# A change to a kernel

A Trainium2 kernel in Tile. Each change is traced through the code before it is run; then its result is given, and at the end why.

## The reference

~~~python
import numpy as np
def setup_inputs():
    m, k, n = 4096, 4096, 4096
    return {
        "a": np.random.randn(m, k).astype(np.float32),
        "b": np.random.randn(k, n).astype(np.float32),
        "alpha": np.float32(0.01),
    }
def reference(a: np.ndarray, b: np.ndarray, alpha: np.float32) -> np.ndarray:
    x = np.matmul(a, b)
    return np.where(x > 0, x, alpha * x)
import numpy as _np_drawn
_drawn = setup_inputs
def setup_inputs():
    _np_drawn.random.seed(242238721)
    return _drawn()
~~~

## The kernel

This version passes the check below. Parts that the changes do not touch are left out, as marked.

~~~python
from contextlib import ExitStack
import concourse.bass as bass
import concourse.tile as tile
from concourse import mybir
from concourse._compat import with_exitstack
from concourse.masks import make_identity
P = 128
DT = mybir.dt.float16
BF16 = mybir.dt.bfloat16
FP32 = mybir.dt.float32
U32 = mybir.dt.uint32
SQUARE = mybir.ActivationFunctionType.Square
I32 = mybir.dt.int32
ADD = mybir.AluOpType.add
SUB = mybir.AluOpType.subtract
# ... lines 16 to 22 left out
KC = 8
KW = KC * P
KU = 4
RUNS = [2, 1]
NT = 512
MT = 4
RM = MT * P
TURNS = [[0], [0, 1], [1, 2, 3], [2, 3]]
# ... lines 31 to 36 stand in the diff
@with_exitstack
def kernel_body(
    ctx: ExitStack,
    tc: tile.TileContext,
    a: bass.AP,
    b: bass.AP,
    alpha,
    out: bass.AP,
):
    nc = tc.nc
    M, K = a.shape
# ... lines 48 to 50 left out
    G = M // (2 * RM)
    J = N // (2 * NT)
    small_pool = ctx.enter_context(tc.tile_pool(name="small", bufs=1))
    a_pool = ctx.enter_context(tc.tile_pool(name="ablk", bufs=2))
    x_pool = ctx.enter_context(tc.tile_pool(name="x", bufs=3))
    b_pool = ctx.enter_context(tc.tile_pool(name="bblk", bufs=2))
    a16_pool = ctx.enter_context(tc.tile_pool(name="a16", bufs=3))
    c_pool = ctx.enter_context(tc.tile_pool(name="c", bufs=2))
    dram_pool = ctx.enter_context(tc.tile_pool(name="kept", bufs=1, space=bass.MemoryType.DRAM))
# ... lines 60 to 72 left out
    half = per * P // 2
# ... lines 74 to 79 left out
    for _ in range(11):
        nc.tensor.matmul(wp, w[:, :P], w, start=True, stop=True)
    at = {}
    bt = {}
    def new_a(g, h, u):
        if (g, h, u) not in at:
            tag = f"a{h + 1}{u // 2 + 1}"
            at[g, h, u] = a_pool.tile([P, KC // 2, RM, 2], DT, name=tag, tag=tag)
        return at[g, h, u]
    def new_b(j, u, nt):
        if (j, u, nt) not in bt:
            tag = f"b{u // 2 + 1}{nt + 1}"
            bt[j, u, nt] = b_pool.tile([P, KC, NT], DT, name=tag, tag=tag)
        return bt[j, u, nt]
    def load_a(row, k0, kw, tiles, to, dt=DT):
# ... lines 95 to 115 left out
    def pieces_a(g, h, u, urgent=False):
# ... lines 117 to 126 left out
        pieces = [piece(mt, tiles, r) for mt in range(0, MT, tiles) for r in range(RUNS[u])]
# ... lines 128 to 144 left out
    def b_rows(j, u, c, wide, nt=None, whole=False):
# ... lines 146 to 155 left out
    def a_cols(t, c, mt, is_plain=False):
        rows = slice(mt * P, (mt + 1) * P)
        return plain(t)[:, c, rows] if is_plain else t[:, c // 2, rows, c % 2]
    def new_bank(i):
        return psum_pool.tile([P, NT], FP32, name="ps", tag=f"ps{i}")
# ... lines 161 to 164 left out
    class Measure:
        def __init__(self, which, parts, pairs, room=None):
            self.which, self.parts, self.pairs, self.room = which, parts, pairs, room
            self.held = []
        def place(self, n):
            if self.room is not None:
                return self.room[n] if isinstance(self.room, list) else self.room[:, n]
            return a16_pool.tile([P, 2048], BF16, name="sq", tag="a16")
        def square(self, n):
            to = self.place(n)
            nc.scalar.activation(to, self.parts[n], SQUARE)
            self.held.append(to)
        def begin(self):
            for n in range(3):
                self.square(n)
        def end(self):
            total, *more = self.held
            nc.vector.tensor_add(total, total, more[0])
            self.square(3)
            nc.vector.tensor_add(total, total, more[1])
            nc.vector.tensor_add(total, total, self.held[3])
            fold(self.which, total, self.place(2), self.pairs)
    def fold(which, total, turned, pairs, weight=1.0):
# ... lines 188 to 204 left out
    class MeasureFirst(Measure):
        def end(self):
            for pairs, n in ((False, 0), (True, 2)):
                if n:
                    self.square(3)
                total = self.held[n]
                nc.vector.tensor_add(total, total, self.held[n + 1])
                fold(self.which, total, self.held[n + 1], pairs, 2.0)
    def halves(t):
        t = t.rearrange("p x y -> p (x y)") if len(t.shape) == 3 else t.rearrange("p c m e -> p (c m e)")
        return [t[:, :2048], t[:, 2048:]]
# ... lines 216 to 229 left out
    for i, (_, h, u, _, _) in enumerate(steps):
        made = pieces_a(0, h, u, i == 1) if i else []
        more = []
        if u not in seen:
            more = [lambda u=u, c=c, nt=nt: load_b(0, u, c, 2, nt)
# ... lines 235 to 241 left out
    part = {}
# ... lines 243 to 245 left out
    def spill(t, h, mt, banks):
        for nt in range(2):
            kept = part[h][:, mt, nt * NT:(nt + 1) * NT]
# ... lines 249 to 255 left out
    def leave_first(h, mt):
        kept = part[h][:, mt, :]
# ... lines 258 to 283 left out
    def turn_a(i, r, tiles):
        k = slice(r * rw, (r + 1) * rw)
        shared = r and tiles == 1
# ... lines 287 to 301 left out
        to = plain(a0)[:, r * per:(r + 1) * per, first * P:(i + tiles) * P]
        turned = turned.rearrange("p c t m -> p c (t m)")
        copy = nc.vector.tensor_copy if r else nc.scalar.copy
        copy(to, turned)
    def round_b(i):
        for nt, copy in ((0, nc.scalar.copy), (1, nc.vector.tensor_copy)):
# ... lines 308 to 310 left out
    late = []
    banks = {}
    open_bank = {"late": False}
    def mm0(mt, c, nt, stop=False):
# ... lines 315 to 324 left out
        for nt in range(2):
# ... lines 326 to 328 left out
        return next(m for m in range(len(order) - n) if order[n + 1 + m][0] == "b")
# ... lines 330 to 352 left out
    room = x_pool.tile([P, 4, KC // 2 * RM], BF16, name="room", tag="x")
    part[0] = x_pool.tile([P, MT, 2 * NT], FP32, name="part", tag="x")
    for fetch in fetches[1]:
        fetch()
    for nt in range(2):
        for mt, c in waiting:
            mm0(mt, c, nt, stop=c == KC - 1)
    turns[1][0](0, 1)
    for mt in range(MT):
# ... lines 362 to 368 left out
    c_rooms = [c_pool.tile([P, 2048], BF16, name="sq", tag=f"c{n % 2}") for n in range(4)]
    first_columns = [
        Measure(1, halves(bt[0, 0, nt]) + halves(bt[0, 1, nt]), False, places)
        for nt, places in enumerate((room, c_rooms))]
    for i in range(1, len(steps)):
        t, h, u, first, last = steps[i]
        head = 0 if not new[i] else KC // 2 if last else KC
# ... lines 376 to 379 left out
            head = KC // RUNS[u]
            groups = [([(mt, c) for mt in range(MT) for c in range(head)], None)]
        groups += [([(mt, c) for c in range(head, KC)], mt if last else None) for mt in range(MT)]
        following = turns[i + 1] if i + 1 < len(steps) else []
        where = [0, 3] if len(following) < 4 else range(4)
        if i > 1 and i + 1 < len(steps):
# ... lines 386 to 391 stand in the diff
        t, h, u, first, last = steps[i]
        if first:
            banks = {(mt, nt): new_bank(2 * mt + nt) for mt in range(MT) for nt in range(2)}
            if h not in part:
                part[h] = x_pool.tile([P, MT, 2 * NT], FP32, name="part", tag="x")
        for g, (todo, leaves) in enumerate(groups):
            for mt, c in todo:
                for nt in range(2):
                    mm(banks[mt, nt], h, u, mt, nt, c, first and c == 0, last and c == KC - 1)
            if i == 5 and g > 1:
                spill(t, h, leaves, banks)
            for piece, turn in enumerate(following):
                if where[piece] == g:
                    turn()
            if leaves is not None and (i != 5 or g == 1):
                spill(t, h, leaves, banks)
            if leaves is not None and t and i != 5:
                leave_first(h, leaves)
        if i == 3:
            for m in first_columns:
                m.begin()
# ... lines 413 to 428 stand in the diff
    def fetch_b(i, quads, ks):
        if i >= len(regions):
            return
# ... lines 432 to 439 stand in the diff
        half = u // 2
        t = b_pool.tile([P, KC, NT], DT, name="b", tag=f"b{half + 1}{nt + 1}")
# ... lines 442 to 449 stand in the diff
            nc.sync.dma_start(t.rearrange("p c n -> p (c n)"), kept_half[j][u - 2, nt])
        else:
            for c in range(0, KC, 4):
                nc.gpsimd.dma_start(t[:, c:c + 4, :], b_rows(j, u, c, 4, nt, g > 0))
            if j == CACHED:
                wide = KC // (RUNS + [1, 1])[u]
                for c in range(0, KC, wide):
                    nc.sync.dma_start(rows_of(kept[nt], u, c, wide, False), t[:, c:c + wide, :])
    have_b = {(0, u, nt): bt[1, u, nt] for u in range(2) for nt in range(2)}
    s = {}
    whole_s = {}
    first_a = at[0, 0, 0]
# ... lines 462 to 473 left out
    def new_s(g, name):
        t = whole_s[g, name] = x_pool.tile([P, 2, KC // 2, RM, 2], DT, name=name, tag="x")
        for k in range(2):
            s[g, name, k] = t[:, k]
        return t
# ... lines 479 to 492 left out
    def operand(g, name, k):
        if name[0] == "s":
            return s[g, name, k]
        return at[g, int(name[1]) - 1, 2 * (int(name[2]) - 1) + k]
# ... lines 497 to 518 left out
    def judge(line):
        ends = small_pool.tile([P, 3, 2], FP32, name="ends")
# ... lines 521 to 527 left out
        most, least, total, ok, more = (
            small_pool.tile([1, 2], FP32, name=name) for name in ("most", "least", "total", "ok", "more"))
        for t, n, op in ((most, 0, MAX), (least, 1, MIN), (total, 2, ADD)):
            nc.vector.tensor_reduce(t, by[:, n], axis=X, op=op)
        nc.vector.tensor_scalar(more, least, EVEN, None, op0=MULT)
        nc.vector.tensor_tensor(ok, most, more, LE)
        for t, limit, op in ((most, GREATEST, LE), (least, LEAST, GE), (total, 1e30, LE)):
            nc.vector.tensor_scalar(more, t, limit, None, op0=op)
            nc.vector.tensor_tensor(ok, ok, more, MULT)
        good = small_pool.tile([1, 1], I32, name="good")
        nc.vector.tensor_tensor(good, ok[:, :1], ok[:, 1:], MULT)
        yield good
# ... lines 540 to 546 stand in the diff
        (3, 0): (B22, [], None, None), (3, 3): (B22, [], None, None),
    }
    PRODUCTS = [("a11", 0, 0), ("a12", 1, 0), ("s2", 0, 0), ("s3", 0, 1), ("s1", 0, 0), ("a22", 1, 0), ("s4", 1, 1)]
# ... lines 550 to 557 stand in the diff
    def a_quarter(t):
        return t.rearrange("p (c m e) -> p c m e", m=HALF, e=2)
    def b_quarter(t):
        return t.rearrange("p (c n) -> p c n", n=HALF)
    def quarters_of_b(i, half, nt):
        return {(k, n): have_b[i, 2 * half + k, nt][:, :, n * HALF:(n + 1) * HALF]
                for k in range(2) for n in range(2)}
    def quarters_of_a(g, name):
        return {(h, k): operand(g, name, k)[:, :, h * HALF:(h + 1) * HALF, :] for h in range(2) for k in range(2)}
    def t3_of_b(y):
        nc.vector.tensor_tensor(y[0, 1], y[1, 1], y[0, 1], SUB)
    def sums_of_b(y, to, some=(2, 4, 1)):
        tt = nc.vector.tensor_tensor
        f = lambda n: b_quarter(to[n])
        if 2 in some:
            tt(f(2), y[0, 1], y[0, 0], ADD)
        if 4 in some:
            tt(f(4), y[1, 0], f(2), SUB)
        if 1 in some:
            tt(f(1), y[1, 1], f(2), SUB)
    def sums_of_a(g, name, room, some=(1, 2, 3, 4), made=None):
        x = {key: q.rearrange("p c m e -> p c (m e)") for key, q in quarters_of_a(g, name).items()}
        made = {} if made is None else made
        def make(n, x0, x1, op):
            if n not in some:
                return
            made[n] = room(n)
            f = lambda t: made[t].rearrange("p (c m) -> p c m", m=2 * HALF) if isinstance(t, int) else x[t]
            nc.vector.tensor_tensor(f(n), f(x0), f(x1), op)
            nc.sync.dma_start(kept_q[name][n - 1], made[n])
        make(1, (1, 0), (1, 1), ADD)
        make(2, 1, (0, 0), SUB)
        make(3, (0, 0), (1, 0), SUB)
        make(4, (0, 1), 2, SUB)
# ... lines 592 to 602 left out
    def sums_of_s3(g, some, room=None):
        x = {key: by_chunk(q) for key, q in quarters_of_a(g, "s3").items()}
        rooms = s3_rooms(g)
        sx = {n: by_chunk(room) for n, room in rooms.items()}
# ... lines 607 to 616 left out
    def load_sums(name, to, which, queue=nc.sync):
        for n in which:
            queue.dma_start(to[n], kept_q[name][n - 1])
    def quarter_product(xq, yq, to, first=False, by_row=False, banks=1):
        order = [(c, m) for c in range(KC) for m in range(2)]
        if by_row:
            order = [(c, m) for m in range(2) for c in range(KC)]
        for c, m in order:
            rows = slice(m * P, (m + 1) * P)
            nc.tensor.matmul(
                to[m], xq[:, c // 2, rows, c % 2], yq[:, c, :],
                start=first and c == 0 and m < banks, stop=c == KC - 1, skip_group_check=True,
            )
    def into(bank):
        return [bank[:, m * HALF:(m + 1) * HALF] for m in range(2)]
    def pair(bank):
        return bank.rearrange("p (m n) -> p m n", m=2)
    def new_a16(_=None):
        return a16_pool.tile([P, QUARTER], DT, name="q16", tag="a16")
    def load_s2(g, k, later=False):
        t = s[g, "s2", k]
        if later:
            nc.vector.memset(t[:, 0, :1, :1], 0.0)
        nc.sync.dma_start(t.rearrange("p c m e -> p (c m e)"), kept_s2[k])
    def keep_s2(g):
        for k in range(2):
            nc.sync.dma_start(kept_s2[k], s[g, "s2", k].rearrange("p c m e -> p (c m e)"))
    def next_a(g, h, half):
# ... lines 645 to 670 stand in the diff
            for mt, k, c in order:
                t = operand(g, name, k)
                nc.tensor.matmul(
                    banks[mt], a_cols(t, c, mt, t is first_a), B(half, nt, k)[:, c, :],
                    start=first and (k, c) == todo[0], stop=(k, c) == todo[-1], skip_group_check=not first,
                )
# ... lines 677 to 687 stand in the diff
            x = quarters_of_a(g, "s3")
            one, other, third, fourth = banks
            t = lambda n: b_quarter(tq[n])
            block = lambda r, n: pairs[r][:, :, n * HALF:(n + 1) * HALF]
            quarter_product(x[0, 1], b[1, 0], into(fourth), True)
            quarter_product(x[0, 0], b[0, 0], into(one), True)
            nc.scalar.copy(block(0, 0), pair(one))
            quarter_product(x[1, 1], t(4), into(third), True)
            nc.scalar.copy(block(1, 0), pair(third))
            quarter_product(sx[2], t(2), into(one))
            nc.scalar.copy(block(0, 1), pair(one))
# ... lines 699 to 704 left out
        def fourth_by_seeds(banks, tq, sx, sq, late, pairs):
            b = quarters_of_b(i, 0, 1)
            x = quarters_of_a(g, "s3")
            chain, shared, one, other = banks
# ... lines 709 to 721 left out
            nc.scalar.copy(one, chain)
            nc.scalar.copy(block(1, 1), pair(chain))
            quarter_product(sx[4], b[1, 1], into(other))
            nc.scalar.copy(block(0, 1), pair(other))
            sq[4] = sq["room"] = late
            load_sums("a22", sq, (4,))
            quarter_product(x[1, 1], t(4), into(one))
            nc.scalar.copy(block(1, 0), pair(one))
            return [(block(r, 1), pair(shared)) for r in (1, 0)]
        def fifth_in_quarters(y, banks, tq, sx, pairs, between):
            b = quarters_of_b(i, 0, 0)
# ... lines 733 to 754 stand in the diff
            quarter_product(a_quarter(sx[1]), t(1), into(shared), True)
            room = copied(1, 0, shared)
            next(between)
            for r in (0, 1):
# ... lines 759 to 764 stand in the diff
        def sixth_in_quarters(pairs, banks, v_pairs, v, y, tq, sq):
            b = quarters_of_b(i, 1, 0)
            x = quarters_of_a(g, "a22")
            chain, shared, one, other = banks
            t = lambda n: b_quarter(tq[n])
            sx = lambda n: a_quarter(sq[n])
            next_t, next_s = {}, {}
            y7 = quarters_of_b(i, 1, 1)
            def more(r, n, t):
                block = pairs[r][:, :, n * HALF:(n + 1) * HALF]
                nc.vector.tensor_add(block, pair(t), block)
            def following(n, room=None):
                next_s[n] = new_a16() if room is None else room
# ... lines 778 to 784 stand in the diff
            leave(v_pairs, 1, 1)
            quarter_product(sx(2), t(2), into(chain))
            nc.scalar.copy(other, chain)
            following(2)
            sums_of_b(y7, next_t, (2,))
            quarter_product(x[0, 1], b[1, 0], into(one))
            more(0, 0, one)
            for r in (0, 1):
                more(r, 1, shared)
            next_t[4] = tq[2]
            if not final:
                sums_of_b(y7, next_t, (4,))
            quarter_product(sx(3), b[0, 1], into(chain))
            nc.scalar.copy(one, chain)
            more(1, 1, chain)
            following(1, sq.get("last"))
            quarter_product(sx(4), b[1, 1], into(other))
            more(0, 1, other)
            following(3, sq.get("room"))
            quarter_product(x[1, 1], t(4), into(one))
            more(1, 0, one)
# ... lines 806 to 835 stand in the diff
            x = quarters_of_a(g, "s4")
            t = lambda n: b_quarter(tq[n])
# ... lines 838 to 844 stand in the diff
            quarter_product(x[0, 0], b[0, 0], ones, True, banks=2)
# ... lines 846 to 855 stand in the diff
                nc.scalar.copy(part(kept[m], 1), ones[m])
# ... lines 857 to 865 stand in the diff
            for m in range(2):
# ... lines 867 to 875 stand in the diff
            for to, bank in zip(acc, banks):
                nc.vector.tensor_add(to, bank, to)
        def add_v():
            for to, more in zip(u2_pairs, v_pairs):
                f = lambda t: t.rearrange("p m n -> p (m n)")
                nc.vector.tensor_add(f(to), f(to), f(more))
        def leave(pairs, h, nt, some=(0, 1)):
            for r, t in enumerate(pairs):
# ... lines 884 to 900 left out
        def fetch_a(h, half, n):
            if n == 0:
                coming["rows", h, half] = small_pool.tile([P, 16], FP32, name="rows", tag=f"rows{half}")
            coming[h, half][n][0]()
        def square_a(h, half, n):
            square_rows(coming[h, half][n][1].held[0], n, coming["rows", h, half])
            if n == MT - 1:
                rows_made.append(coming["rows", h, half])
        def turn_a_in(h, half, n):
            coming[h, half][n][1]()
            square_a(h, half, n)
        def bring_a(h, half, some=range(MT)):
            if turning:
# ... lines 914 to 965 stand in the diff
            next(judged)
# ... lines 967 to 976 stand in the diff
            b_sum(B(1, 0, ks[0]), B(1, 0, ks[0]), B(0, 0, ks[0]), SUB)
            t3_of_b(quarters_of_b(i, 0, 1))
            bring_a(0, 0, [1, 2])
        u1_pairs, _ = keep(z, side)
        leave(u1_pairs, 0, 0)
        if g:
            bring_a(0, 0, [3])
        if in_fourth:
            for k in ks:
                b_sum(B(1, 0, k), B(1, 0, k), B(0, 0, k), SUB)
        if final:
# ... lines 988 to 990 left out
        if i == 0:
            sum_a(g, "s4")
        for k in [] if in_fourth else ks[1:] if turning and g else ks:
            b_sum(B(1, 0, k), B(1, 0, k), B(0, 0, k), SUB)
        if turning and g:
            for n in range(3):
                fetch_a(0, 1, n)
        if first_of_group and g:
            keep_x21(g, "s4")
# ... lines 1000 to 1006 stand in the diff
        if late_ones:
            late_ones[0].begin()
# ... lines 1009 to 1015 stand in the diff
            tq, sx4 = {2: t[:, 0], 4: t[:, 1], 1: t[:, 2]}, t[:, 3]
            sums_of_b(quarters_of_b(i, 0, 1), tq, (2, 4, 1))
# ... lines 1018 to 1024 stand in the diff
                if len(halves_of) == 1:
                    b_sum(to, x1, to, SUB)
                else:
                    nc.vector.tensor_tensor(to, x1, to, SUB)
# ... lines 1029 to 1037 stand in the diff
            sq = {4: t[:, 3]}
# ... lines 1039 to 1045 stand in the diff
            else:
# ... lines 1047 to 1086 stand in the diff
            parts = fourth_by_seeds(z, tq, {**s3_rooms(g), 4: a_quarter(late)}, sq, late, v_pairs)
            for to, bank in parts:
                nc.vector.tensor_add(to, bank, to)
            add_v()
            tq = t6
            sums_of_b(y6, tq, (4,))
        elif turning and g:
            v_pairs, v, parts = fourth_in_quarters(z, tq, {**s3_rooms(g), 4: a_quarter(sx4)})
            if turning:
                for n in range(3):
                    turn_a_in(0, 1, n)
            for n, (to, bank) in enumerate(parts):
                nc.vector.tensor_add(to, bank, to)
# ... lines 1100 to 1106 stand in the diff
            product(3, z, True)
            v_pairs, v = keep(z, side)
        if in_quarters and first_of_group:
            tq = {2: t[:, 0], 1: t[:, 1], 4: t[:, 2]}
        fetch_b(i + 1, [(0, 1)], (1, 0) if in_fourth else (0, 1) if turning and g else ks)
        if turning:
            new_s(g + 1, "s2")
# ... lines 1114 to 1121 left out
            load_x21(g, "s4")
        for m in late_ones[1:]:
            m.begin()
            m.end()
        if in_quarters and first_of_group:
            t3_of_b(quarters_of_b(i, 1, 0))
            sums_of_b(quarters_of_b(i, 1, 0), tq)
            t3_of_b(quarters_of_b(i, 1, 1))
            add_v()
        if not in_fourth:
            product(4, y, False)
# ... lines 1133 to 1139 stand in the diff
            leave(v_pairs, 1, 1)
        if turning:
            for n in range(1, MT):
                turn_a_in(1, 0, n)
            note_rows(1)
        if fifth:
            fifth = measure(i + 1, *fifth)
            fifth.begin()
            fifth.end()
        if not in_fourth:
            fetch_b(i + 1, [(0, 0)], ks)
# ... lines 1151 to 1164 left out
        if sixth:
            sixth = measure(i + sixth[0], *sixth)
            sixth.begin()
            sixth.end()
        if turning:
            note_rows()
            fetch_a(1, 1, 3)
            coming[1, 1][3][1]()
            for name in ("s1", "s2"):
                sum_a(g + 1, name)
# ... lines 1175 to 1188 stand in the diff
            fetch_b(i + 1, [(1, 1)], ks)
            kept_c, _ = keep(y, side)
            if turning:
                square_a(1, 1, 3)
            leave(kept_c, 0, 1)
        side = 1 - side
    back = dram_pool.tile([MT, P, NT], FP32, name="back")
    about_to_leave = 2 * regions[-1][0], 2 * regions[-1][1] + 1
    with tc.If(even == 0):
        for m in range(M // RM):
# ... lines 1199 to 1207 left out
            for n in range(N // NT):
                banks = [new_bank(n % 2 * 4 + mt) for mt in range(MT)]
# ... lines 1210 to 1229 left out
    for to, t in last:
# ... lines 1231 to 1259 left out
~~~

## The check

Each version is built for the chip and then run in the instruction-level simulator with its race detector on. The run must end, and the outputs must be finite and agree with the reference within bounds. A version can fail by a data race, a semaphore race, a deadlock, NaN or inf, wrong values, a read of memory that it has not written, or a refusal by the build. The simulator fills memory that was never written with NaN and refuses most reads of bytes that still belong to an earlier tile. Tile gives a tile its slot at its first write; tiles of one tag take their slots in the order in which the code first writes them, while other ready work may be reordered; a deadlock over slots is found when the kernel is built.

## Change 1, to the kernel above

~~~diff
--- before.py
+++ after.py
@@ -31,6 +31,7 @@
 CACHED = 2
 LAST = 1
 OTHERS = (0, 3)
+KEPT_T = {CACHED: 1, 0: 2, 3: 2}
 EVEN = 4.0
 GREATEST = 1e7
 LEAST = 1.0
@@ -386,6 +387,7 @@
             for fetch in fetches[i + 1]:
                 fetch()
         if i == 5:
+            first_measure.end()
             for u, nt in ((u, nt) for u in range(2) for nt in range(2)):
                 for c in range(0, KC, 4):
                     load_b(1, u, c, 4, nt)
@@ -413,16 +415,19 @@
         if i == 4:
             for m in first_columns:
                 m.end()
+            first_measure = Measure(0, halves(at[0, 1, 0]) + halves(at[0, 1, 1]), True, room)
+            first_measure.begin()
         if i == 5:
             for mt in range(MT):
                 leave_first(h, mt)
         if i == 5:
-            first_measure = Measure(0, halves(at[0, 1, 0]) + halves(at[0, 1, 1]), True, room)
-            first_measure.begin()
+            last_columns = Measure(1, halves(bt[0, 2, 0]) + halves(bt[0, 3, 0]), False, c_rooms)
+            last_columns.begin()
         if i == 6:
-            first_measure.end()
+            last_columns.end()
     kept = dram_pool.tile([2, KU * KW, NT], DT, name="kept")
-    kept_t = {name: dram_pool.tile([2, P, KC * NT], DT, name=f"kept_{name}") for name in ("t3", "t2")}
+    kept_t = {(name, j): dram_pool.tile([2, P, KC * NT], DT, name=f"kept_{name}_{j}")
+              for name in ("t3", "t2") for j in KEPT_T}
     kept_half = {j: dram_pool.tile([2, 2, P, KC * NT], DT, name=f"kept_half{j}") for j in (LAST, *OTHERS)}
     regions = [(0, j) for j in range(1, J)]
     regions += [(g, j) for g in range(1, G) for j in ([2, 0, 3, 1] if g < G - 1 else [2, 0, 1, 3])]
@@ -432,8 +437,8 @@
         for half, nt in quads:
             for k in ks:
                 fetch_unit(i, 2 * half + k, nt)
-    def move_t(name, t, k, out, queue=nc.sync):
-        ends = kept_t[name][k], t.rearrange("p c n -> p (c n)")
+    def move_t(name, j, t, k, out, queue=nc.sync):
+        ends = kept_t[name, j][k], t.rearrange("p c n -> p (c n)")
         queue.dma_start(*(ends if out else ends[::-1]))
     def fetch_unit(i, u, nt, later=False):
         g, j = regions[i]
@@ -442,8 +447,8 @@
         have_b[i, u, nt] = t
         if later:
             nc.vector.memset(t[:, :1, :1], 0.0)
-        if g > 1 and j == CACHED and (half, nt) == (0, 1):
-            move_t("t3", t, u, False)
+        if g > KEPT_T.get(j, G) and (half, nt) == (0, 1):
+            move_t("t3", j, t, u, False)
         elif g and j == CACHED:
             nc.sync.dma_start(t, rows_of(kept[nt], u, 0, KC, True))
         elif half and (g and j == LAST or g > 1 and j in OTHERS):
@@ -540,7 +545,7 @@
     A11, A12, A22 = (0, 0, 0), (0, 0, 1), (0, 1, 1)
     B11, B12, B21, B22 = ((1, half, nt) for half in range(2) for nt in range(2))
     EARLY = {
-        (1, 3): [B11], (2, 0): [B21], (2, 3): [B21], (2, 1): [B12], (3, 1): [B11, B21],
+        (1, 3): [B11], (1, 1): [B11], (2, 3): [B21], (2, 1): [B12], (3, 1): [B21],
     }
     MEASURED = {
         (0, 1): (None, [A11, B22], B12, B11), (0, 2): (B21, [B22, A22], B12, A12),
@@ -550,8 +555,8 @@
     HALF = NT // 2
     QUARTER = KC * HALF
     kept_s2 = dram_pool.tile([2, P, KC * RM], DT, name="kept_s2")
-    kept_q = {name: dram_pool.tile([4, P, QUARTER], DT, name=f"kept_q{name}") for name in ("a22", "s4", "s1")}
-    FIFTH = {(1, 0), (1, 3), (2, 0), (2, 3), (3, 0), (3, 1), (3, 3)}
+    kept_q = {name: dram_pool.tile([4, P, QUARTER], DT, name=f"kept_q{name}") for name in ("a22", "s4", "s1", "a11")}
+    FIRST = {(2, 3), (3, 1), (3, 3)}
     kept_s3 = dram_pool.tile([P, QUARTER], DT, name="kept_s3")
     kept_x21 = {name: dram_pool.tile([P, QUARTER], DT, name=f"kept_x{name}") for name in ("a22", "s4")}
     side = 0
@@ -645,26 +650,42 @@
         made = [p for k in range(2) for p in pieces_a(g, h, 2 * half + k)]
         return made
     in_quarters = False
+    Y, Z = [4, 5, 6, 7], [0, 1, 2, 3]
     for i, (g, j) in enumerate(regions):
         ks = (1, 0) if in_quarters else (0, 1)
         late_s2 = in_quarters
         final = i == len(regions) - 1
         turning = i + 1 < len(regions) and regions[i + 1][0] != g
         B = lambda half, nt, k: have_b[i, 2 * half + k, nt]
-        ybank = 0 if i % 2 == 0 else 4
-        zbank = 4 - ybank
+        in_first = (g, j) in FIRST
+        if in_first:
+            shared_bank = Z[1]
+            Y, Z = [Z[2], Z[3], Y[0], Z[0]], [Y[1], Y[2], Z[1], Y[3]]
+        else:
+            Y, Z = Z, Y
         def keep_half():
             for nt in range(2):
                 for k in ks:
                     nc.sync.dma_start(kept_half[j][k, nt], B(1, nt, k).rearrange("p c n -> p (c n)"))
         def product(n, banks, first):
             name, half, nt = PRODUCTS[n]
+            if in_first:
+                for k in ks:
+                    for q in (0, 1, 3, 2):
+                        for c in range(KC):
+                            for m, to in enumerate(into(banks[q])):
+                                nc.tensor.matmul(
+                                    to, a_cols(operand(g, name, k), c, q // 2 * 2 + m),
+                                    B(half, nt, k)[:, c, q % 2 * HALF:(q % 2 + 1) * HALF],
+                                    start=False, stop=(k, c) == (ks[-1], KC - 1), skip_group_check=True,
+                                )
+                return
             ks_here = (0, 1) if n == 0 and second_of_group else ks
             todo = [(k, c) for k in ks_here for c in range(KC)]
             order = [(mt, k, c) for k, c in todo for mt in range(MT)]
-            if n == 0 or n == 2 and in_fourth:
+            if n == 0:
                 order[-16:] = [(mt, k, c) for mt in range(MT) for k, c in todo[-4:]]
-            elif n == 1 or n == 4 and in_fourth:
+            elif n == 1:
                 order[:16] = [(mt, k, c) for mt in range(MT) for k, c in todo[:4]]
             if n == 0 and late_s2:
                 order = [(mt, k, c) for k in ks_here for mts in ((0, 1), (2, 3)) for c in range(KC) for mt in mts]
@@ -677,11 +698,22 @@
         def new_c(side):
             pairs = [c_pool.tile([P, 2, NT], FP32, name="c", tag=f"c{side}") for _ in range(2)]
             return pairs, [pairs[mt // 2][:, mt % 2, :] for mt in range(MT)]
+        def onto(y, r, n):
+            if in_first:
+                return into(y[2 * r + n])
+            return [y[2 * r + m][:, n * HALF:(n + 1) * HALF] for m in range(2)]
+        def pieces(pairs, banks):
+            if in_first:
+                return [(pairs[q // 2][:, :, q % 2 * HALF:(q % 2 + 1) * HALF], pair(banks[q])) for q in range(4)]
+            return [(pairs[mt // 2][:, mt % 2, :], banks[mt]) for mt in range(MT)]
         def keep(banks, side):
             pairs, kept = new_c(side)
-            for mt in range(MT):
-                nc.scalar.copy(kept[mt], banks[mt])
+            for to, bank in pieces(pairs, banks):
+                nc.scalar.copy(to, bank)
             return pairs, kept
+        def add_pieces(pairs, banks):
+            for to, bank in pieces(pairs, banks):
+                nc.vector.tensor_add(to, bank, to)
         def fourth_in_quarters(banks, tq, sx):
             pairs, kept = new_c(side)
             b = quarters_of_b(i, 0, 1)
@@ -733,22 +765,25 @@
             x = quarters_of_a(g, "s1")
             chain, shared = banks[:2]
             t = lambda n: b_quarter(tq[n])
-            onto = lambda r, n: [y[2 * r + m][:, n * HALF:(n + 1) * HALF] for m in range(2)]
+            onto_y = lambda r, n: onto(y, r, n)
             def copied(r, n, bank):
                 room = pairs[r][:, :, n * HALF:(n + 1) * HALF]
                 nc.scalar.copy(room, pair(bank))
                 return room
             def more(r, n, room):
-                for m, to in enumerate(onto(r, n)):
+                if in_first:
+                    nc.vector.tensor_add(pair(y[2 * r + n]), pair(y[2 * r + n]), room)
+                    return
+                for m, to in enumerate(onto_y(r, n)):
                     nc.vector.tensor_add(to, to, room[:, m])
-            quarter_product(x[0, 1], b[1, 0], onto(0, 0))
+            quarter_product(x[0, 1], b[1, 0], onto_y(0, 0))
             quarter_product(x[0, 0], b[0, 0], into(chain), True)
             one = copied(0, 0, chain)
-            quarter_product(a_quarter(sx[4]), b[1, 1], onto(0, 1))
+            quarter_product(a_quarter(sx[4]), b[1, 1], onto_y(0, 1))
             next(between)
             quarter_product(a_quarter(sx[2]), t(2), into(chain))
             other = copied(0, 1, chain)
-            quarter_product(x[1, 1], t(4), onto(1, 0))
+            quarter_product(x[1, 1], t(4), onto_y(1, 0))
             more(0, 0, one)
             more(0, 1, other)
             next(between)
@@ -759,6 +794,10 @@
                 more(r, 1, room)
             quarter_product(a_quarter(sx[3]), b[0, 1], into(chain))
             last = copied(1, 1, chain)
+            if in_first:
+                more(1, 0, last)
+                more(1, 1, last)
+                return
             for m in range(2):
                 to = pair(y[2 + m])
                 nc.vector.tensor_add(to, to, last[:, m].unsqueeze(1).to_broadcast([P, 2, HALF]))
@@ -778,7 +817,7 @@
                 load_sums("s4", next_s, (n,), nc.scalar)
             quarter_product(x[0, 0], b[0, 0], into(chain), True)
             nc.scalar.copy(one, chain)
-            add(v, y)
+            add_pieces(v_pairs, y)
             quarter_product(sx(1), t(1), into(shared), True)
             following(4)
             next_t[2] = tq[1]
@@ -806,30 +845,83 @@
             next_t[1] = tq[4]
             sums_of_b(y7, next_t, (1, 4) if final else (1,))
             return next_t, next_s
-        def seventh_in_quarters(y, one, other, tq, sq):
+        def seventh_in_quarters(y, one, other, tq, sq, between):
             pairs, kept = new_c(side)
             b = quarters_of_b(i, 1, 1)
             x = quarters_of_a(g, "s4")
             t = lambda n: b_quarter(tq[n])
             sx = lambda n: a_quarter(sq[n])
             block = lambda r, n: pairs[r][:, :, n * HALF:(n + 1) * HALF]
-            onto = lambda r, n: [y[2 * r + m][:, n * HALF:(n + 1) * HALF] for m in range(2)]
-            quarter_product(x[0, 1], b[1, 0], onto(0, 0))
+            quarter_product(x[0, 1], b[1, 0], onto(y, 0, 0))
             quarter_product(x[0, 0], b[0, 0], into(one), True)
             nc.scalar.copy(block(0, 0), pair(one))
-            quarter_product(sx(4), b[1, 1], onto(0, 1))
-            quarter_product(x[1, 1], t(4), onto(1, 0))
+            quarter_product(sx(4), b[1, 1], onto(y, 0, 1))
+            next(between)
+            quarter_product(x[1, 1], t(4), onto(y, 1, 0))
+            next(between)
             quarter_product(sx(2), t(2), into(one))
             nc.scalar.copy(block(0, 1), pair(one))
+            next(between)
             quarter_product(sx(1), t(1), into(other), True)
+            next(between)
             nc.vector.tensor_add(block(0, 1), pair(other), block(0, 1))
             quarter_product(sx(3), b[0, 1], into(one))
+            next(between)
             for n in (1, 0):
                 nc.scalar.copy(block(1, n), pair(one))
             nc.vector.tensor_add(block(1, 1), pair(other), block(1, 1))
-            for mt in range(MT):
-                nc.vector.tensor_add(kept[mt], y[mt], kept[mt])
+            add_pieces(pairs, y)
             return pairs
+        def nothing():
+            while True:
+                yield
+        def for_the_first(tq, sq, first_t, first_s):
+            y1 = quarters_of_b(i + 1, 0, 0)
+            tt = nc.vector.tensor_tensor
+            f = lambda n: b_quarter(first_t[n])
+            first_s[1] = new_a16()
+            load_sums("a11", first_s, (1,))
+            yield
+            first_s[2] = tq[4]
+            load_sums("a11", first_s, (2,))
+            yield
+            first_t[3], first_t[2] = new_a16(), tq[2]
+            tt(f(3), y1[1, 1], y1[0, 1], SUB)
+            tt(f(2), f(3), y1[0, 0], ADD)
+            yield
+            first_t[1], first_s[3] = new_a16(), tq[1]
+            tt(f(1), y1[1, 1], f(2), SUB)
+            load_sums("a11", first_s, (3,))
+            yield
+            first_s[4] = sq[3]
+            load_sums("a11", first_s, (4,))
+            yield
+        def first_in_quarters(y, shared, z, tq, sq):
+            room = new_c(side)[0][1][:, :, :HALF]
+            b = quarters_of_b(i, 0, 0)
+            x = quarters_of_a(g, "a11")
+            one, other, third, chain = y
+            t = lambda n: b_quarter(tq[n])
+            sx = lambda n: a_quarter(sq[n])
+            quarter_product(x[0, 0], b[0, 0], into(chain), True)
+            nc.scalar.copy(one, chain)
+            quarter_product(sx(1), t(1), into(shared), True)
+            nc.scalar.copy(room, pair(shared))
+            tq[4] = new_a16()
+            nc.vector.tensor_tensor(t(4), b[1, 0], t(2), SUB)
+            quarter_product(sx(2), t(2), into(chain))
+            nc.scalar.copy(other, chain)
+            quarter_product(x[0, 1], b[1, 0], into(one))
+            nc.scalar.copy(z[0], one)
+            quarter_product(sx(3), t(3), into(chain))
+            nc.scalar.copy(third, chain)
+            nc.vector.tensor_add(pair(chain), pair(chain), room)
+            quarter_product(sx(4), b[1, 1], into(other))
+            nc.vector.tensor_add(pair(other), pair(other), room)
+            quarter_product(x[1, 1], t(4), into(third))
+            z[2] = new_bank(Z[2])
+            for to, bank in ((3, chain), (1, other), (2, third)):
+                nc.scalar.copy(z[to], bank)
         def seventh_at_the_end(y, one, other, tq, sq, one_more):
             pairs, kept = new_c(side)
             b = quarters_of_b(i, 1, 1)
@@ -838,7 +930,7 @@
             sx = lambda n: a_quarter(sq[n])
             block = lambda r, n: pairs[r][:, :, n * HALF:(n + 1) * HALF]
             part = lambda t, n: t[:, n * HALF:(n + 1) * HALF]
-            onto = lambda r, n: [part(y[2 * r + m], n) for m in range(2)]
+            of_y = lambda mt, n: onto(y, mt // 2, n)[mt % 2]
             ones = [part(bank, 0) for bank in (one, one_more)]
             def more(mt, n, bank):
                 nc.vector.tensor_add(part(kept[mt], n), bank, part(kept[mt], n))
@@ -846,10 +938,10 @@
             for m in range(2):
                 nc.scalar.copy(part(kept[m], 0), ones[m])
             for mt in (2, 3):
-                nc.scalar.copy(part(kept[mt], 1), part(y[mt], 1))
-            quarter_product(x[0, 1], b[1, 0], onto(0, 0))
+                nc.scalar.copy(part(kept[mt], 1), of_y(mt, 1))
+            quarter_product(x[0, 1], b[1, 0], onto(y, 0, 0))
             for mt in range(2):
-                more(mt, 0, part(y[mt], 0))
+                more(mt, 0, of_y(mt, 0))
             leaky(block(0, 0))
             quarter_product(sx(2), t(2), ones)
             for m in range(2):
@@ -857,9 +949,9 @@
             quarter_product(sx(1), t(1), into(other), True)
             for r in (1, 0):
                 nc.vector.tensor_add(block(r, 1), pair(other), block(r, 1))
-            quarter_product(sx(4), b[1, 1], onto(0, 1))
+            quarter_product(sx(4), b[1, 1], onto(y, 0, 1))
             for mt in range(2):
-                more(mt, 1, part(y[mt], 1))
+                more(mt, 1, of_y(mt, 1))
             leaky(block(0, 1))
             even = nc.values_load(good[0:1, 0:1], min_val=0, max_val=1)
             quarter_product(sx(3), b[0, 1], ones, by_row=True)
@@ -867,9 +959,9 @@
                 more(2 + m, 1, ones[m])
                 nc.scalar.copy(part(kept[2 + m], 0), ones[m])
             leaky(block(1, 1))
-            quarter_product(x[1, 1], t(4), onto(1, 0), by_row=True)
+            quarter_product(x[1, 1], t(4), onto(y, 1, 0), by_row=True)
             for mt in (2, 3):
-                more(mt, 0, part(y[mt], 0))
+                more(mt, 0, of_y(mt, 0))
                 leaky(part(kept[mt], 0))
             return even, [(place(g, 0, mt, j, 1), kept[mt]) for mt in range(MT)]
         def add(acc, banks):
@@ -914,52 +1006,62 @@
                 for n in some:
                     fetch_a(h, half, n)
                     turn_a_in(h, half, n)
-        y = [new_bank(ybank + mt) for mt in range(MT)]
-        z = [new_bank(zbank + mt) for mt in range(MT)]
+        y = [new_bank(Y[mt]) for mt in range(MT)]
+        z = [None if in_first and mt == 2 else new_bank(Z[mt]) for mt in range(MT)]
         middle, late_ones, fifth, sixth = MEASURED.get((g, j), (None, [], None, None))
         middle = middle and measure(i, *middle)
         late_ones = [measure(i, *x) for x in late_ones]
         first_of_group = i == 0 or regions[i - 1][0] != g
         in_quarters = g > 0 and not turning
         in_fourth = in_quarters and not first_of_group
-        in_fifth = (g, j) in FIFTH
+        next_first = not final and regions[i + 1] in FIRST
         second_of_group = in_fourth and regions[i - 2][0] != g
         early = [measure(i, *block) for block in EARLY.get((g, j), [])]
-        for m in early[:1]:
+        at_once, afterwards = ([], early) if in_first else (early[:1], early[1:])
+        for m in at_once:
             m.begin()
         if first_of_group and g:
             keep_s2(g)
-        product(0, y, True)
+        if in_first:
+            shared = new_bank(shared_bank)
+            first_in_quarters(y, shared, z, first_t, first_s)
+            new_s(g, "s2")
+            load_s2(g, ks[0])
+        else:
+            product(0, y, True)
         if second_of_group:
             sums_of_s3(g, (2,))
-        for m in early[:1]:
+        for m in at_once:
             m.end()
-        for mt in range(MT):
-            nc.scalar.copy(z[mt], y[mt])
-        if second_of_group and g in [of for of, _ in FIFTH]:
+        if not in_first:
+            for mt in range(MT):
+                nc.scalar.copy(z[mt], y[mt])
+        if second_of_group:
             sums_of_a(g, "s1", new_a16)
-        for m in early[1:]:
+        for m in afterwards:
             m.begin()
-        have_t2 = g > 1 and j == CACHED
+        have_t2 = g > KEPT_T.get(j, G)
         if have_t2:
             for k in ks:
                 t = have_b[i, k, 0] = b_pool.tile([P, KC, NT], DT, name="b", tag="b11")
-                move_t("t2", t, k, False, nc.scalar)
+                move_t("t2", j, t, k, False, nc.scalar)
         if middle:
             middle.begin()
         for k in ks:
             if have_t2:
+                if late_s2:
+                    load_s2(g, ks[1], True)
                 break
             b_sum(B(0, 1, k), B(1, 1, k), B(0, 1, k), SUB)
             if late_s2 and k == ks[0]:
                 load_s2(g, ks[1], True)
             b_sum(B(0, 0, k), B(0, 1, k), B(0, 0, k), ADD)
-            if g == 1 and j == CACHED:
-                move_t("t3", B(0, 1, k), k, True)
-                move_t("t2", B(0, 0, k), k, True)
+            if g == KEPT_T.get(j):
+                move_t("t3", j, B(0, 1, k), k, True)
+                move_t("t2", j, B(0, 0, k), k, True)
         if middle:
             middle.end()
-        for m in early[1:]:
+        for m in afterwards:
             m.end()
         if final:
             judged = judge(a16_pool.tile([1, P * 6], FP32, name="line", tag="a16"))
@@ -967,10 +1069,16 @@
         if g == 1 and j in OTHERS:
             keep_half()
         note_rows()
+        a11_sums = first_of_group and g in [of for of, _ in FIRST]
+        made = {}
+        if a11_sums:
+            sums_of_a(g, "a11", new_a16, (1, 2, 3), made)
         if first_of_group:
             sum_a(g, "s3")
             if g:
                 sum_a(g, "s4")
+        if a11_sums:
+            sums_of_a(g, "a11", new_a16, (4,), made)
         bring_a(0, 0, range(1 if g else 4))
         product(1, z, False)
         if turning and g:
@@ -1000,7 +1108,7 @@
             sums_of_a(g, "s4", new_a16)
         if not g:
             bring_a(0, 1)
-        if in_fifth:
+        if in_fourth:
             s5 = {n: new_a16() for n in (4, 2, 1)}
             load_sums("s1", s5, (4, 2, 1))
         product(2, y, False)
@@ -1009,7 +1117,7 @@
         u2_pairs, u2 = keep(y, 1 - side)
         if g:
             t = x_pool.tile([P, 4, QUARTER], DT, name="q", tag="x")
-        if in_fifth:
+        if in_fourth:
             s5[3] = t[:, 3]
             load_sums("s1", s5, (3,))
         if turning and g:
@@ -1018,7 +1126,7 @@
             nc.sync.dma_start(sx4, kept_s3)
         for k in ks:
             halves_of = [slice(None)]
-            if in_fifth and k == ks[1]:
+            if in_fourth and k == ks[1]:
                 halves_of = [slice(n * HALF, (n + 1) * HALF) for n in range(2)]
             for n in halves_of:
                 to, x1 = B(0, 0, k)[:, :, n], B(1, 1, k)[:, :, n]
@@ -1029,9 +1137,6 @@
             if in_fourth and k == ks[0]:
                 y7 = quarters_of_b(i, 0, 1)
                 t3_of_b(y7)
-                if not in_fifth:
-                    tq = {n: new_a16() for n in (2, 1)}
-                    sums_of_b(y7, tq, (2, 1))
         if late_ones:
             late_ones[0].end()
         if in_quarters and first_of_group:
@@ -1039,7 +1144,7 @@
             sums_of_a(g, "a22", lambda n: sq.setdefault(n, sq[4] if n == 4 else new_a16()))
             sq["room"] = t[:, 3]
             keep_x21(g, "a22")
-        z = [new_bank(zbank + mt) for mt in range(MT)]
+        z = [new_bank(Z[mt]) for mt in range(MT)]
         def s3_fourth(room):
             if second_of_group:
                 sums_of_s3(g, (4,), room)
@@ -1047,40 +1152,30 @@
                 nc.sync.dma_start(room, kept_s3)
         if in_fourth:
             y6 = quarters_of_b(i, 1, 0)
-            if in_fifth:
-                t5 = {2: t[:, 0], 1: t[:, 1], 4: t[:, 2]}
-                y5 = quarters_of_b(i, 0, 0)
-                t3_of_b(y5)
-                sums_of_b(y5, t5)
-                tq, sq = {}, {}
-                def for_the_fourth():
-                    tq[2] = new_a16()
-                    sums_of_b(y7, tq, (2,))
-                    yield
-                    tq[1] = new_a16()
-                    sums_of_b(y7, tq, (1,))
-                    s3_fourth(t[:, 0])
-                    yield
-                    sq[1] = new_a16()
-                    load_sums("a22", sq, (1,))
-                    tq[4] = t[:, 2]
-                    sums_of_b(y7, tq, (4,))
-                    yield
-                v_pairs, v = new_c(side)
-                fifth_in_quarters(y, z, t5, s5, v_pairs, for_the_fourth())
-                z = [new_bank(zbank + n) for n in (2, 3, 1, 0)]
-                t6 = {2: t[:, 1], 1: t[:, 3], 4: t[:, 2]}
-                late = t[:, 0]
-            else:
-                tq[4], late = t[:, 0], t[:, 3]
-                s3_fourth(late)
+            t5 = {2: t[:, 0], 1: t[:, 1], 4: t[:, 2]}
+            y5 = quarters_of_b(i, 0, 0)
+            t3_of_b(y5)
+            sums_of_b(y5, t5)
+            tq, sq = {}, {}
+            def for_the_fourth():
+                tq[2] = new_a16()
+                sums_of_b(y7, tq, (2,))
+                yield
+                tq[1] = new_a16()
+                sums_of_b(y7, tq, (1,))
+                s3_fourth(t[:, 0])
+                yield
+                sq[1] = new_a16()
+                load_sums("a22", sq, (1,))
+                tq[4] = t[:, 2]
                 sums_of_b(y7, tq, (4,))
-                t6 = {2: t[:, 1], 1: t[:, 2], 4: t[:, 0]}
-                sq = {1: new_a16()}
-                load_sums("a22", sq, (1,))
-                product(4, y, False)
-                v_pairs, v = new_c(side)
-            fetch_b(i + 1, [(0, 0)], (1, 0) if in_fifth else ks)
+                yield
+            v_pairs, v = new_c(side)
+            fifth_in_quarters(y, z, t5, s5, v_pairs, for_the_fourth())
+            z = [new_bank(Z[n]) for n in (2, 3, 1, 0)]
+            t6 = {2: t[:, 1], 1: t[:, 3], 4: t[:, 2]}
+            late = t[:, 0]
+            fetch_b(i + 1, [(0, 0)], (1, 0))
             t3_of_b(y6)
             sums_of_b(y6, t6, (2, 1))
             t3_of_b(quarters_of_b(i, 1, 1))
@@ -1100,7 +1195,7 @@
             if turning:
                 add_v()
             if turning:
-                z = [new_bank(zbank + mt) for mt in range(MT)]
+                z = [new_bank(Z[mt]) for mt in range(MT)]
                 for mt in range(MT):
                     nc.scalar.copy(z[mt], u2[mt])
         else:
@@ -1133,7 +1228,7 @@
         if turning:
             new_s(g + 1, "s1")
         if in_quarters:
-            banks = [new_bank(zbank + n) for n in range(MT)]
+            banks = [new_bank(Z[n]) for n in range(MT)]
             tq, sq = sixth_in_quarters(u2_pairs, banks, v_pairs, v, y, tq, sq)
         else:
             add(v, y)
@@ -1175,14 +1270,17 @@
         if in_quarters:
             if first_of_group:
                 sums_of_s3(g, (1, 3))
-            rest = y, new_bank(zbank + 3), new_bank(zbank + 2), tq, sq
+            rest = y, new_bank(Z[3]), new_bank(Z[2]), tq, sq
             if final:
-                even, last = seventh_at_the_end(*rest, new_bank(zbank + 1))
+                even, last = seventh_at_the_end(*rest, new_bank(Z[1]))
             else:
-                kept_c = seventh_in_quarters(*rest)
+                first_t, first_s = {}, {}
+                between = for_the_first(tq, sq, first_t, first_s) if next_first else nothing()
+                kept_c = seventh_in_quarters(*rest, between)
                 fetch_b(i + 1, [(1, 1)], (1, 0))
-                new_s(g, "s2")
-                load_s2(g, 1)
+                if not next_first:
+                    new_s(g, "s2")
+                    load_s2(g, 1)
                 leave(kept_c, 0, 1)
         else:
             product(6, y, False)
~~~

### Trace

1. The diff in order.
 - `KEPT_T`, per-column DRAM `kept_t`, and `move_t(name, j, ...)`. `fetch_unit` loads t3 into tags b11/b12 for more columns.
 - The prologue Measures move: `first_measure` begins at i == 4 in `room`, and a new `last_columns` uses `c_rooms`.
 - `EARLY` is edited, `FIFTH` is removed, and `FIRST` and `kept_q["a11"]` are added.
 - `Y, Z` become permuted bank lists. `product`, `keep`, `add_pieces`, `onto` and `more` gain a layout of one bank per quarter.
 - `for_the_first` and `first_in_quarters` are new and use tag a16, the x tile `t` and PSUM banks. `new_s`/`load_s2` move for FIRST regions.

2. Regions. G = J = 4. The g=2 order is 2,0,3,1 and the g=3 order is 2,0,1,3. FIRST regions follow (2,0), (3,0) and (3,1), all of which are `in_fourth`, so their predecessors run `seventh_in_quarters`. No FIRST region is turning. The old `FIFTH` set is exactly the `in_fourth` regions: (1,0), (1,3), (2,0), (2,3), (3,0), (3,1), (3,3). Replacing the test changes nothing there.

3. Banks. At i = 0 the swap gives Y=[0..3], Z=[4..7], as the old even case did. For a FIRST region the right side uses the old lists: Y=[Z2,Z3,Y0,Z0], Z=[Y1,Y2,Z1,Y3], and `shared_bank` is old Z1. The eight names are distinct, with shared and new `Z[2]` the same bank. Is that bank held twice? `z[2]` starts as None, and `z[2] = new_bank(Z[2])` comes after `nc.scalar.copy(room, pair(shared))`, the last read of shared. One tile follows the other.

4. Written bits in `first_in_quarters`. `one`, `other` and `third` receive a ScalarE copy and then matmuls without start. The Trainium skill's PSUM page says engine writes leave the bits alone, so old bits must be set.
 - `one` is old Z2, seventh's `other`: `quarter_product(..., True)` starts only at c=0, m=0, and m=1 then writes its columns, so all 512 are set.
 - `other` is old Z3, seventh's `one`, likewise full.
 - `third` is old Y0, an accumulator with both halves written.
 - `chain` and `shared` begin with their own start.
 - The z banks Y1, Y2, Y3 were accumulators, and Z1 was just filled by shared. `product` with `start=False` therefore adds to the copied values everywhere.

5. Algebra. chain = P1, one = P1, shared = P5, chain += s2·t2, other = chain. one += A12·B21 gives C11. chain += s3·t3 is copied to third, then += P5 gives C22. other += s4·B22 + P5 gives C12. third += A22·t4 gives C21. The operands are t3 = y11−y01, t2 = t3+y00, t1 = y11−t2 and t4 = y10−t2, whose sign suits an addition. This matches Winograd. y order is quarter 2r+n, and `pieces` places q at `pairs[q // 2]`, columns `q % 2`, with `pair` giving [P,2,256] on both sides.

6. In the FIRST `product`, `a_cols(..., q // 2 * 2 + m)` and the B slice `q % 2` agree with that layout, and z[2] comes last. `more` adds one [P,2,256] SBUF room to one PSUM bank. The `last` branch adds to quarters (1,0) and (1,1), as the broadcast did. Each VectorE add has at most one PSUM input, which the skill requires. `of_y` yields [P,256] in either layout.

7. Are seventh's buffers overwritten while needed? In sixth, tq = {2: t[:,1], 1: t[:,3], 4: t[:,2]} becomes next_t[2]=t[:,3], [4]=t[:,1], [1]=t[:,2], while sq[3] is `late` = t[:,0].
 - Trip 1 comes after sx(4)'s product: a16 for first_s[1].
 - Trip 2 comes after t(4): loads over tq[4].
 - Trip 3 comes after sx(2),t(2): writes tq[2] and a new a16.
 - Trip 4 comes after sx(1),t(1): tq[1] and a16.
 - Trip 5 comes after sx(3): sq[3].
 Five yields meet five `next` calls, each after the previous reader in code order, so Tile's dependencies hold the writes.

8. a16 slots (3). Seventh's sq[4], sq[2], sq[1] leave in the order that first_s[1], first_t[3], first_t[1] arrive. The fourth, `tq[4] = new_a16()`, comes after the last use of sx(1), t(1). `afterwards` Measures begin only after the whole product. No slot waits on a later instruction.

9. x slots. `t` must outlive seventh, since first_t/first_s are views of it. `if not next_first` withholds `new_s`; the FIRST branch calls it and `load_s2(g, ks[0])`, k = 1, after the last read of t. k = 0 comes in the b_sum loop. Does the have_t2 `break` skip it at (3,0) or (3,3)? The new `if late_s2: load_s2(g, ks[1], True)` runs first. At (3,2) `late_s2` holds the preceding turning region's False.

10. `kept_q["a11"]`: `a11_sums` writes all four at (2,2) and (3,2), before any load in (2,0) or later. The split call passes `made`, so n=4 finds tile 2; tile 1's slot is free for it. Whether `sum_a` uses a16 is left out.

11. kept_t: (2,0) and (2,3) store t3/t2 from raw B after product 0; (3,0) and (3,3) load them. The t2 tiles take b11 slots after the last read of raw B11. MEASURED for those two asks only for B22, so nothing measures t3 as raw B12. `for_the_first` reads `have_b[i+1]` B11, fetched after fifth.

12. c slots: `new_c(side)[0][1]` writes one tile. It is last read by the two adds, before `keep(z, side)` needs both slots.

13. Prologue. `room` is reused after `first_columns` ends at i == 4; the measure ends at the top of i == 5. `last_columns` reuses `c_rooms` until i == 6. Would `leave_first` at i == 5 want c slots? Its printed line takes `part[h]`; the rest is left out. bt[0,2,0] and bt[0,3,0] are tag b21, while the loads at i == 5 take u < 2. Dropping B21 from (2,0) is matched by this measure; B11 of column 1 moves to (1,1).

14. Forecast: the riskiest new access is the accumulation without start on ScalarE-seeded banks in `first_in_quarters`. It is closed by the full-width matmuls in seventh's `one` and `other` and in the old accumulator. The remaining doubt lies in left-out lines and slot timing. A pass is expected.

Verdict before the run: it passes the check (chance of passing: 80 in 100).

### Result

The version passed the check. It also gave the right result on a Trainium2 chip.

## Why change 1 passed

A near version read memory that it had not written, or went out of bounds:

~~~text
RuntimeError: Attempt to read data for sbuf tensor s2_10561 (id: 545) accessed memory that's potentially conflicting with
  - q_10105 (line 1117, id: 526)
~~~

From that version to this one:

~~~diff
--- before.py
+++ after.py
@@ -1050,4 +1050,6 @@
         for k in ks:
             if have_t2:
+                if late_s2:
+                    load_s2(g, ks[1], True)
                 break
             b_sum(B(0, 1, k), B(1, 1, k), B(0, 1, k), SUB)
~~~

The weakest place is the load of the second half of `s2`. In an `in_fourth` region `ks` is (1, 0). `load_s2(g, ks[0])`, or the tail's `load_s2(g, 1)`, fills only k = 1 of the tile that `new_s(g, "s2")` takes from tag `x`. Half 0 comes only from `load_s2(g, ks[1], True)`.

In the passing kernel `have_t2` held at (2,2) and (3,2). Both follow a turning region, so `late_s2` was False and the `break` skipped no load of `s2`. `KEPT_T` makes `have_t2` true at (3,0) and (3,3) too, where `late_s2` is True. This version loads half 0 before the `break`.

The near version lacks exactly those two lines. `product(2, y, False)` then reads half 0 of `s2`, which still holds the earlier tile of tag `x`. The message names both tiles: a read of `s2_10561` conflicting with `q_10105`, the `q` tile. Region (3,0), the first such one, is likely. The rule, that the simulator refuses most reads of bytes that still belong to an earlier tile, comes from the check's description, and the message shows it for this read; the missing write comes from the code.

This version also gave the right result on the chip. The near version on a chip: not run.

The trace in hindsight. The forecast was right. Step 9 decided it: it asked whether the `break` skips half 0 at (3,0) or (3,3), and closed that with the added `load_s2(g, ks[1], True)`. One detail of step 1 is false: `fetch_unit` loads t3 only where `(half, nt) == (0, 1)`, so into tag b12 alone; tag b11 takes t2, loaded in the main loop as step 11 says. The bank permutation, the five yields against five `next` calls, the `t` slices and the a16 order recount correctly. Step 13 left `leave_first` and its use of c slots on left-out lines; the pass settles that doubt. Step 14 named the seeded banks as the riskiest access, though the near version broke at the place step 9 had closed.

To carry over. When a change widens the condition of an early `break`, list what the rest of that loop body writes and check, for each newly admitted case, that those bytes are still written before they are read. A skip that was harmless under the old condition may have rested on a second flag, here `late_s2`, being False.
